# A change to a kernel

A Trainium2 kernel in raw Bass. Each change is traced through the code before it is run; then its result is given, and at the end why.

## The inputs

From the reference program:

~~~python
D_MODEL = 1024
BATCH = 1
SEQ = 512
DEPTH = 1
HEAD_DIM = 64
HEADS_PER_GROUP = D_MODEL // 2 // HEAD_DIM
ATTN_PATTERN = ((128, 1), (512, 4), (2048, 16))
N_ATTN_GROUPS = len(ATTN_PATTERN)
ATTN_WIDTH = HEADS_PER_GROUP * HEAD_DIM
QKV_GROUP_WIDTH = N_ATTN_GROUPS * ATTN_WIDTH
BLK = 128
SSM_WIDTH = D_MODEL // 2
SSM_GROUP = 16
SSM_GROUPS = SSM_WIDTH // SSM_GROUP
SSM_STATE = 64
DT_MIN = 1e-3
DT_MAX = 1e-1
D_FF = ((8 * D_MODEL + 3 * 256 - 1) // (3 * 256)) * 256
EPS = 1e-6
IN_COLS = 3 * QKV_GROUP_WIDTH + SSM_WIDTH + 2 * D_MODEL
SPLIT_POINTS = (QKV_GROUP_WIDTH, 2 * QKV_GROUP_WIDTH, 3 * QKV_GROUP_WIDTH,
                3 * QKV_GROUP_WIDTH + SSM_WIDTH, 3 * QKV_GROUP_WIDTH + SSM_WIDTH + D_MODEL)
kernel_name = "hybrid_gated_dilated_attn_s5_swiglu"
_drawn_inputs = setup_inputs
def setup_inputs(seed: int = 0) -> dict:
    key = jax.random.key(seed)
    ks = jax.random.split(key, 24)
    f32 = jnp.float32
    def normal(k, shape, scale):
        return jax.random.normal(k, shape, f32) * scale
    n_idx = jnp.arange(SSM_STATE, dtype=f32)
    return {
        "x": normal(ks[0], (BATCH, SEQ, D_MODEL), 1.0),
        "g_mix": 1.0 + normal(ks[1], (DEPTH, D_MODEL), 0.02),
        "w_in": normal(ks[2], (DEPTH, D_MODEL, IN_COLS), D_MODEL ** -0.5),
        "g_q": 1.0 + normal(ks[3], (DEPTH, HEAD_DIM), 0.02),
        "g_k": 1.0 + normal(ks[4], (DEPTH, HEAD_DIM), 0.02),
        "w_attn_proj": normal(ks[5], (DEPTH, ATTN_WIDTH, D_MODEL), ATTN_WIDTH ** -0.5),
        "lambda_re": -0.5 + normal(ks[6], (DEPTH, SSM_GROUPS, SSM_STATE), 0.01),
        "lambda_im": math.pi * n_idx + normal(ks[7], (DEPTH, SSM_GROUPS, SSM_STATE), 0.01),
        "log_dt": jax.random.uniform(ks[8], (DEPTH, SSM_GROUPS), f32, math.log(DT_MIN), math.log(DT_MAX)),
        "b_re": normal(ks[9], (DEPTH, SSM_GROUPS, SSM_STATE, SSM_GROUP), (2 * SSM_GROUP) ** -0.5),
        "b_im": normal(ks[10], (DEPTH, SSM_GROUPS, SSM_STATE, SSM_GROUP), (2 * SSM_GROUP) ** -0.5),
        "c_re": normal(ks[11], (DEPTH, SSM_GROUPS, SSM_GROUP, SSM_STATE), (2 * SSM_STATE) ** -0.5),
        "c_im": normal(ks[12], (DEPTH, SSM_GROUPS, SSM_GROUP, SSM_STATE), (2 * SSM_STATE) ** -0.5),
        "d_skip": normal(ks[13], (DEPTH, SSM_WIDTH), 1.0),
        "w_glu_a": normal(ks[14], (DEPTH, SSM_WIDTH, D_MODEL), SSM_WIDTH ** -0.5),
        "w_glu_b": normal(ks[15], (DEPTH, SSM_WIDTH, D_MODEL), SSM_WIDTH ** -0.5),
        "w_out": normal(ks[16], (DEPTH, D_MODEL, D_MODEL), D_MODEL ** -0.5),
        "g_ffn": 1.0 + normal(ks[17], (DEPTH, D_MODEL), 0.02),
        "w_ffn_gate": normal(ks[18], (DEPTH, D_MODEL, D_FF), D_MODEL ** -0.5),
        "w_ffn_up": normal(ks[19], (DEPTH, D_MODEL, D_FF), D_MODEL ** -0.5),
        "w_ffn_down": normal(ks[20], (DEPTH, D_FF, D_MODEL), D_FF ** -0.5),
    }
def setup_inputs(seed=0):
    import zlib
    import numpy as np
    out = dict(_drawn_inputs(seed))
    spreads = {}
    factors = {'g_mix': 8.0,
     'g_q': 8.0,
     'g_k': 8.0,
     'lambda_re': 64.0,
     'lambda_im': 39.088,
     'log_dt': 39.408,
     'b_re': 55.128,
     'b_im': 56.256,
     'c_re': 55.448,
     'c_im': 55.392,
     'g_ffn': 3.942}
    for name, (base, spread) in spreads.items():
        noise = np.random.default_rng([zlib.crc32(name.encode()), seed]).standard_normal(out[name].shape)
        drawn = base * np.exp(spread * noise) if base else spread * noise
        out[name] = __import__('jax').numpy.asarray(drawn.astype(out[name].dtype))
    for name, factor in factors.items():
        out[name] = (out[name] * factor).astype(out[name].dtype)
    return out
~~~

## The kernel

This version passes the check below. Parts that the changes do not touch are left out, as marked.

~~~python
from contextlib import ExitStack
import numpy as np
import concourse.bass as bass
from concourse import mybir
F32 = mybir.dt.float32
F32R = mybir.dt.float32r
ALU = mybir.AluOpType
ACT = mybir.ActivationFunctionType
AX_X = mybir.AxisListType.X
P = 128
SEQ = 512
DM = 1024
TB = SEQ // P
KT = DM // P
HD = 64
NPAIR = 4
AW = 512
FF = 2816
FT = FF // P
FB = FF // 256
EPS = 1e-6
NG = 32
NPR = NG // 2
CH = 16
CL = 8
NC = SEQ // CL
WRAW = 4
WSPL = 2
W_V0 = 0
W_U = W_V0 + 4
W_V1 = W_U + 4
W_QK = W_V1 + 4
W_V2 = W_QK + 24
W_GATE = W_V2 + 4
W_MIX = W_GATE + 16
W_OUT = W_MIX + 12
W_FFN = W_OUT + 8
W_DOWN = W_FFN + 4 * FB
W_END = W_DOWN + FT
TWO_PI = 6.283185307179586
# ... lines 41 to 43 left out
ROUND = 12582912.0
PI_BELOW = 3.1415925
NEG = -1.0e30
N_PARAMS = 3
PARAMS = 16 * N_PARAMS
SMALL = 3 + 2 * KT + CH + 4
def build(nc, t):
    with ExitStack() as ctx:
        sems = {}
        def sem(name):
            if name not in sems:
                sems[name] = ctx.enter_context(nc.semaphore(name))
            return sems[name]
        def sb(stack, name, shape, dt=F32):
            return stack.enter_context(nc.sbuf_tensor(name, shape, dt))
        hT_hi = sb(ctx, "hT_hi", [P, KT, SEQ], F32R)
        hT_lo = sb(ctx, "hT_lo", [P, KT, SEQ], F32R)
        w_raw = sb(ctx, "w_raw", [P, WRAW, 1024])
        w_hi = sb(ctx, "w_hi", [P, WSPL, 1024], F32R)
# ... lines 63 to 65 left out
        small = sb(ctx, "small", [P, SMALL])
        gmixT = small[:, 0:KT]
        gffnT = small[:, KT:2 * KT]
        eye16 = small[:, 2 * KT:2 * KT + CH]
        dsk = small[:, 2 * KT + CH:2 * KT + CH + 4]
        gqk = small[:, 2 * KT + CH + 4:SMALL]
        row_ss = sb(ctx, "row_ss", [P, TB])
        row_ss2 = sb(ctx, "row_ss2", [P, TB])
        row_r = sb(ctx, "row_r", [P, TB])
        minus_half = sb(ctx, "minus_half", [P, 1])
        ones = sb(ctx, "ones", [P, P])
        norm_row = sb(ctx, "norm_row", [P, TB])
        norm_all = sb(ctx, "norm_all", [P, SEQ])
        with nc.sbuf_tensor("early", [P, 34816], F32) as early:
            pass
        at = [0]
        def cut(arena, n, at=at):
            at[0] += n
            return arena[:, at[0] - n:at[0]]
        x_in_f = cut(early, TB * DM)
        zs = cut(early, 2 * TB * AW).rearrange("p (b m c) -> p b m c", b=2, m=TB)
# ... lines 87 to 103 left out
        z_r = cut(early, 32)
        z_t = cut(early, 32)
        zsq = cut(early, 2048)
        xt = x_in_f.rearrange("p (k t) -> p k t", k=KT)
        sq = zs.rearrange("p b m c -> p (b m c)")
        uT = x_in_f[:, 0:4 * SEQ].rearrange("p (m x) -> p m x", m=4)
        w1T = x_in_f.rearrange("p (r q x) -> p r q x", r=2, q=NPR)
        aB = aB_f.rearrange("p (r q k c) -> p r q k c", r=2, q=NPR, k=CL)
        toep = toep_f.rearrange("p (g x) -> p g x", g=NG)
        rot = rot_f.rearrange("p (r q c) -> p r q c", r=2, q=NPR)
        uc = uc_f.rearrange("p (g c) -> p g c", g=NG)
        m8row = m8row_f.rearrange("p (q c) -> p q c", q=NPR)
        ctr = ctr_f.rearrange("p (r q c) -> p r q c", r=2, q=NPR)
        bb = bb_f.rearrange("p (r q c) -> p r q c", r=2, q=NPR + 1)
        kall = kall_f[:, 0:512].rearrange("p (q x) -> p q x", q=4)
        bb2 = toep_f[:, 2560:2560 + 2 * NPR * 2 * CH].rearrange("p (r q h c) -> p r q h c", r=2, q=NPR, h=2)
        xst = x_in_f.rearrange("p (r q h c) -> p r q h c", r=2, q=NPR, h=2)
        turned = [aB_f[:, n * 1024:(n + 1) * 1024] for n in range(4)]
        ygelu = rot_f
        LR, LI, DT, ZR, ANG, KQ, RR, DEN, SQ, RD, MAG, M8, SIN, S2, COS, NR, T1, T2, CR, CI, ER, EI, FR, FI = range(24)
        sv = [states[:, n, :] for n in range(24)]
        late_stack = ExitStack()
        yT_hi = sb(late_stack, "yT_hi", [P, 4, SEQ], F32R)
        yT_lo = sb(late_stack, "yT_lo", [P, 4, SEQ], F32R)
        attn_stack = ExitStack()
        o_sum = sb(attn_stack, "o_sum", [P, NPAIR * 2, SEQ])
        attn_stack.close()
        aT_hi = sb(late_stack, "aT_hi", [P, 4, SEQ], F32R)
        aT_lo = sb(late_stack, "aT_lo", [P, 4, SEQ], F32R)
        late = sb(late_stack, "late", [P, 26624])
        late_stack.close()
        off = lambda a, n: late[:, a:a + n]
        zt = off(0, 3072).rearrange("p (s n c) -> p s n c", s=6, n=TB)
        V_AT, V_STEP = 3072, 12544
        vt = [off(V_AT + b * V_STEP, 1536).rearrange("p (g n c) -> p g n c", g=3, n=TB) for b in range(2)]
        qT = off(4608, 1536).rearrange("p (g t) -> p g t", g=3)
        kT = off(6144, 1536).rearrange("p (g t) -> p g t", g=3)
        negs = off(7680, 1024).rearrange("p (b k) -> p b k", b=2)
        prob = off(8704, 1024).rearrange("p (b k) -> p b k", b=2)
        probT = off(9728, 2048).rearrange("p (b k) -> p b k", b=4)
        ost = [off(25344 + 32 * b, 32).rearrange("p (s n h e) -> p s n h e", s=2, n=TB, h=2) for b in range(2)]
        stats = off(25408, 128).rearrange("p (s n c) -> p s n c", s=2, n=TB)
        stats_nat = off(25536, 64).rearrange("p (n c) -> p n c", n=TB)
        yT_raw = off(11808, 2048).rearrange("p (m x) -> p m x", m=4)
        gate = off(17152, 8192).rearrange("p (m t) -> p m t", m=16)
        a_raw = off(0, 2048).rearrange("p (m t) -> p m t", m=4)
        a_tmp = off(2048, 2048).rearrange("p (m t) -> p m t", m=4)
        shares = off(4096, 4096).rearrange("p (s n c) -> p s n c", s=2, n=TB)
        cmb = off(9728, 5 * 2 * 32).rearrange("p (x s n g) -> p x s n g", x=5, s=2, n=TB)
        sgb = off(13856, 2048).rearrange("p (m t) -> p m t", m=4)
        x1 = off(0, 4096).rearrange("p (n c) -> p n c", n=TB)
        xn2 = off(4096, 4096).rearrange("p (n c) -> p n c", n=TB)
        s_raw = off(8192, FT * SEQ).rearrange("p (m t) -> p m t", m=FT)
        sg = off(19456, 1024).rearrange("p (m t) -> p m t", m=2)
        oT = off(20480, 4096).rearrange("p (m t) -> p m t", m=KT)
        y_out = off(4096, 4096).rearrange("p (n c) -> p n c", n=TB)
        ps = ctx.enter_context(nc.psum_tensor("ps", [P, 8, 512], F32))
        z_d = nc.dram_tensor("z_d", (9, SEQ, AW), F32, kind="Internal").ap()
        u_d = nc.dram_tensor("u_d", (NG * CH, CL, NC), F32, kind="Internal").ap()
        k_d = nc.dram_tensor("k_d", (NG, CH, CL * CH), F32, kind="Internal").ap()
        y_d = nc.dram_tensor("y_d", (NG * CH, CL, NC), F32, kind="Internal").ap()
        o_d = nc.dram_tensor("o_d", (SEQ, 4 * NPAIR), F32, kind="Internal").ap()
        raw_landed = [sem(f"raw_landed{s}") for s in range(WRAW)]
        w_hi_done, w_lo_done = sem("w_hi_done"), sem("w_lo_done")
        gemm_steps = sem("gemm_steps")
        act_evac, dve_evac = sem("act_evac"), sem("dve_evac")
        misc_act, misc_dve = sem("misc_act"), sem("misc_dve")
        params_in = sem("params_in")
        xt_loaded = [sem(f"xt_loaded{n}") for n in range(TB)]
        gains_in, ident_in = sem("gains_in"), sem("ident_in")
        sq_done, sq_sum, norm_sums, norm_eps, norm_done = (
            sem("sq_done"), sem("sq_sum"), sem("norm_sums"), sem("norm_eps"), sem("norm_done"))
        norm_spread = sem("norm_spread")
        z_root, z_newton = sem("z_root"), sem("z_newton")
        zt_k_in, yT_in = sem("zt_k_in"), sem("yT_in")
        act_tab, dve_tab, pool_tab = sem("act_tab"), sem("dve_tab"), sem("pool_tab")
        sumsq_done, row_r_done, xn_done = sem("sumsq_done"), sem("row_r_done"), sem("xn_done")
        x_turned, hT_hi_done, hT_lo_done = sem("x_turned"), sem("hT_hi_done"), sem("hT_lo_done")
        u_stored, uc_loaded = sem("u_stored"), sem("uc_loaded")
        z_stored, z_sq, z_sum, z_scaled, z_step = sem("z_stored"), sem("z_sq"), sem("z_sum"), sem("z_scaled"), sem("z_step")
        w1_filled, kall_done, kall_out = sem("w1_filled"), sem("kall_done"), sem("kall_out")
        k_stored, toep_in, xst_zeroed = sem("k_stored"), sem("toep_in"), sem("xst_zeroed")
        s_done, scan_step, xst_done, y_done = sem("s_done"), sem("scan_step"), sem("xst_done"), sem("y_done")
        y_stored, yT_hi_done, yT_lo_done = sem("y_stored"), sem("yT_hi_done"), sem("yT_lo_done")
        zt_qk_in, zt_v_in = sem("zt_qk_in"), sem("zt_v_in")
        qk_turned, scores_done, prob_done, prob_turned, o_done = (
            sem("qk_turned"), sem("scores_done"), sem("prob_done"), sem("prob_turned"), sem("o_done"))
        stats_done, stats_out, stats_in = sem("stats_done"), sem("stats_out"), sem("stats_in")
        cmb_dve, cmb_act, shares_done, shares_wide, shares_spread, spread_used, a_done, aT_hi_done, aT_lo_done = (
            sem("cmb_dve"), sem("cmb_act"), sem("shares_done"), sem("shares_wide"), sem("shares_spread"), sem("spread_used"), sem("a_done"),
            sem("aT_hi_done"), sem("aT_lo_done"))
        glu_done, mix_mul, mix_done, mix_hi_done, mix_lo_done = (
            sem("glu_done"), sem("mix_mul"), sem("mix_done"), sem("mix_hi_done"), sem("mix_lo_done"))
        x1_in = sem("x1_in")
        s_raw_done, s_hi_done, s_lo_done = sem("mid_done"), sem("mid_hi_done"), sem("mid_lo_done")
        down_done, down_evac, out_turned, out_done, out_stored = (
            sem("down_done"), sem("down_evac"), sem("out_turned"), sem("out_done"), sem("out_stored"))
        MA_C, MA_W1, MA_K, MA_Y = 1, 5, 6, 10
        MD_W1, MD_S = 4, 5
        MA_PAIR, MD_PAIR = 11, 15
        MA_ATT, MD_ATT = MA_Y + NPAIR * MA_PAIR, MD_S + NPAIR * MD_PAIR
        def ma_probT(u):
            return 3 + u + 1
        def md_scores(u):
            return 3 + u + 1 + max(0, (u - 2) // 2)
        def md_out(n):
            return 3 + min(8, 2 * n + 4) + n + 1
        AE_U, DE_U = 0, 4
        AE_Z, DE_Z = AE_U + 18, DE_U + 18
        AE_G, DE_G = AE_Z + 16, DE_Z + 16
        AE_GLU, DE_GLU = AE_G + 8, DE_G + 8
        DE_MIX = DE_GLU + 8
        DE_OUT = DE_MIX + 8
        AE_F, DE_F = AE_GLU + 2 * FB, DE_OUT + 2 * FB
        def wait_apart(eng, *waits):
            values = [eng.to_reg(value) for _, value in waits]
            eng.wait_ge(params_in, PARAMS)
            for (s, _), value in zip(waits, values):
                eng.wait_ge(s, value)
        def store_z(eng, sec, par):
            eng.dma_start(z_d[bass.ds(sec, 1)].rearrange("s (m p) c -> p (s m) c", p=P),
                          zs[:, bass.ds(par, 1)].rearrange("p b m c -> p (b m) c")).then_inc(z_stored, 16)
        TAB = {}
        ctx.enter_context(nc.allow_non_contiguous_dma(reason="small parameters"))
        block = ctx.enter_context(nc.Block())
        def in_cols(cc):
            return lambda j, h: t["w_in"][bass.ds((2 * j + h) * P, P), bass.ds(cc * 512, 512)]
        def cols(w, c):
            return lambda j, h: w[(2 * j + h) * P:(2 * j + h + 1) * P, c * 512:(c + 1) * 512]
        @block.sync
        def _(sp):
            def load(w, j, src, slot=None):
                if not (isinstance(w, int) and w < WRAW):
                    sp.wait_ge(w_lo_done, w - WRAW + 1)
                for h in range(2):
                    sp.dma_start(w_raw[:, j % WRAW, h * 512:(h + 1) * 512], src(j, h)).then_inc(raw_landed[j % WRAW], 16)
            sp.dma_start(small[:, 0:SMALL - 1], t["small"]).then_inc(gains_in, 16)
            for j in range(4):
                sp.dma_start(xt[:, 2 * j:2 * j + 2], t["xt"][:, 2 * j:2 * j + 2]).then_inc(xt_loaded[j], 16)
                load(W_V0 + j, j, in_cols(6))
            pin = lambda dst, src: sp.dma_start(dst, src).then_inc(params_in, 16)
            pin(states[:, LR:DT + 1, :].rearrange("p n q -> p (n q)"), t["poles"])
# ... lines 246 to 274 left out
            def load_rows(sec, dst, i, done):
                src = z_d[sec][:, bass.ds(i * P, P)]
                if sec % 3 == 0:
                    sp.dma_start(dst.rearrange("p (n c) -> p n c", n=TB), src.rearrange("(n p) c -> p n c", p=P)
                                 ).then_inc(done, 16)
                else:
                    v = src.rearrange("(m a b) c -> a m b c", a=4, b=4)
                    for b in range(4):
                        sp.dma_start(dst[:, b * P:(b + 1) * P], v[:, :, b]).then_inc(done, 16)
            def load_pair(i, sections):
                for s in sections:
                    load_rows(s, off(s * 512, 512), i, zt_qk_in if s < 4 else zt_k_in)
            def load_values(i):
                for g in range(3):
                    load_rows(6 + g, late[:, bass.ds((i % 2) * V_STEP + (V_AT + g * 512), 512)], i, zt_v_in)
# ... lines 290 to 296 left out
            sp.wait_ge(z_stored, 16 * 9)
            load_values(0)
            sp.wait_ge(y_stored, 16 * CL)
            with sp.Fori(1, NPAIR) as i:
                load(W_GATE + 4 * i, 0, in_cols(i + 10))
                sp.wait_ge(qk_turned, 6 * i)
                load_pair(i, range(6))
                load(W_GATE + 4 * i + 1, 1, in_cols(i + 10))
                sp.wait_ge(o_done, 4 * i - 3)
                load_values(i)
                for j in range(2, 4):
                    load(W_GATE + 4 * i + j, j, in_cols(i + 10))
            w = W_MIX
            for mat, c in (("b", 0), ("a", 0), ("b", 1), ("a", 1), ("p", 0), ("p", 1)):
                src = t[{"b": "w_glu_b", "a": "w_glu_a", "p": "w_attn_proj"}[mat]]
                for j in range(2):
                    sp.wait_ge(w_lo_done, w - WRAW + 1)
                    for h in range(2):
                        sp.dma_start(w_raw[:, w % WRAW, h * 512:(h + 1) * 512],
                                     cols(src, c)(j, h)).then_inc(raw_landed[w % WRAW], 16)
                    w += 1
            for c in range(2):
                for j in range(4):
                    load(W_OUT + 4 * c + j, j, cols(t["w_out"], c))
                if c == 0:
                    sp.wait_ge(aT_lo_done, 4)
                    sp.dma_start(x1, t["x"].rearrange("b (n p) c -> p (b n) c", p=P)).then_inc(x1_in, 16)
            with sp.Fori(0, FB) as f:
                for j in range(4):
                    sp.wait_ge(w_lo_done, W_FFN - WRAW + 1 + j + 4 * f)
                    for h, name in enumerate(("w_ffn_gate", "w_ffn_up")):
                        sp.dma_start(w_raw[:, j, h * 512:(h + 1) * 512].rearrange("p (k c) -> p k c", k=2),
                                     t[name][2 * j * P:(2 * j + 2) * P, bass.ds(f * 256, 256)]
                                     .rearrange("(k p) c -> p k c", p=P)).then_inc(raw_landed[j], 16)
            def down(w, j, row):
                sp.wait_ge(w_lo_done, w - WRAW + 1)
                for h in range(2):
                    sp.dma_start(w_raw[:, j, h * 512:(h + 1) * 512],
                                 t["w_ffn_down"][bass.ds(row * P, P), h * 512:(h + 1) * 512]).then_inc(raw_landed[j], 16)
            with sp.Fori(0, FT // 4) as q:
                for j in range(4):
                    down(W_DOWN + j + 4 * q, j, q * 4 + j)
            for j in range(FT % 4):
                down(W_DOWN + FT // 4 * 4 + j, j, FT // 4 * 4 + j)
            for n in range(TB):
                sp.wait_ge(out_done, 2 * (n + 1))
                sp.dma_start(t["out"][0, n * P:(n + 1) * P, :], y_out[:, n]).then_inc(out_stored, 16)
            sp.wait_ge(out_stored, 16 * TB)
        @block.gpsimd
        def _(pool):
            n_tab = [0]
            def tab(ins):
                n_tab[0] += 1
                ins.then_inc(pool_tab, 1)
                pool.wait_ge(pool_tab, n_tab[0])
            def tt(out, a, b, op):
                tab(pool.tensor_tensor(out, a, b, op))
            def cmul(out_r, out_i, ar, ai, br, bi, tmp):
                tt(out_r, ar, br, ALU.mult)
                tt(tmp, ai, bi, ALU.mult)
                tt(out_r, out_r, tmp, ALU.subtract)
                tt(out_i, ar, bi, ALU.mult)
                tt(tmp, ai, br, ALU.mult)
                tt(out_i, out_i, tmp, ALU.add)
            tab(pool.memset(minus_half[:, :], -0.5))
            tab(pool.memset(ones[:, :], 1.0))
            def row_root(n):
                ss = row_ss[:, n:n + 1]
                tab(pool.tensor_scalar(ss, ss, 1.0 / DM, EPS, ALU.mult, ALU.add))
                pool.tensor_tensor(row_r[:, n:n + 1], ss, minus_half[:, 0:1], ALU.pow).then_inc(row_r_done, 1)
            for half in range(2):
                at = half * 2048
                pool.wait_ge(sq_done, half + 1)
                tt(sq[:, at:at + 1024], sq[:, at:at + 1024], sq[:, at + 1024:at + 2048], ALU.add)
                tt(sq[:, at:at + 512], sq[:, at:at + 512], sq[:, at + 512:at + 1024], ALU.add)
            pool.tensor_tensor(sq[:, 0:512], sq[:, 0:512], sq[:, 2048:2560], ALU.add).then_inc(sq_sum, 1)
            tab(pool.memset(bb_f, 0.0))
            pool.wait_ge(norm_eps, 1)
            pool.tensor_tensor(norm_row[:, :], norm_row[:, :], minus_half[:, 0:1].to_broadcast([P, TB]), ALU.pow
                               ).then_inc(norm_done, 1)
            pool.wait_ge(act_tab, 5)
            pool.wait_ge(dve_tab, 14)
            pool.wait_ge(params_in, PARAMS)
            tt(sv[COS], sv[S2], sv[S2], ALU.mult)
            tab(pool.tensor_scalar(sv[COS], sv[COS], -2.0, 1.0, ALU.mult, ALU.add))
            tab(pool.memset(apw[:, 0, 0, :], 1.0))
            tab(pool.memset(apw[:, 1, 0, :], 0.0))
            tt(apw[:, 0, 1, :], sv[MAG], sv[COS], ALU.mult)
            tt(apw[:, 1, 1, :], sv[MAG], sv[SIN], ALU.mult)
            tab(pool.tensor_scalar(sv[NR], apw[:, 0, 1, :], -1.0, None, ALU.add))
            tt(sv[T1], sv[NR], sv[LR], ALU.mult)
            tt(sv[T2], apw[:, 1, 1, :], sv[LI], ALU.mult)
            tt(sv[T1], sv[T1], sv[T2], ALU.add)
            tt(sv[CR], sv[T1], sv[RD], ALU.mult)
            tt(sv[T1], apw[:, 1, 1, :], sv[LR], ALU.mult)
            tt(sv[T2], sv[NR], sv[LI], ALU.mult)
            tt(sv[T1], sv[T1], sv[T2], ALU.subtract)
            tt(sv[CI], sv[T1], sv[RD], ALU.mult)
            over_ch = lambda a: a.unsqueeze(2).to_broadcast([P, NPR, CH])
            cmul(bb[:, 0, 0:NPR, :], bb[:, 1, 0:NPR, :], bnat[:, 0], bnat[:, 1], over_ch(sv[CR]), over_ch(sv[CI]),
                 toep_f[:, 0:NPR * CH].rearrange("p (q c) -> p q c", q=NPR))
            for k, n in ((1, 1), (2, 2), (4, 4)):
                at_k = lambda r: apw[:, r, k:k + 1, :].to_broadcast([P, n, NPR])
                cmul(apw[:, 0, k + 1:k + 1 + n, :], apw[:, 1, k + 1:k + 1 + n, :],
                     apw[:, 0, 1:1 + n, :], apw[:, 1, 1:1 + n, :], at_k(0), at_k(1),
                     toep_f[:, 0:n * NPR].rearrange("p (k q) -> p k q", k=n))
            tab(pool.tensor_scalar(apn, apw[:, 1], -1.0, None, ALU.mult))
            for_k = lambda a, n: a[:, 0:n, :].rearrange("p k q -> p q k").unsqueeze(3).to_broadcast([P, NPR, n, CH])
            for_c = lambda a, n: a.unsqueeze(2).to_broadcast([P, NPR, n, CH])
            tmp = lambda n: toep_f[:, 0:NPR * n * CH].rearrange("p (q k c) -> p q k c", q=NPR, k=n)
            cmul(aB[:, 0], aB[:, 1], for_k(apw[:, 0], CL), for_k(apw[:, 1], CL),
                 for_c(bb[:, 0, 0:NPR], CL), for_c(bb[:, 1, 0:NPR], CL), tmp(CL))
            pool.wait_ge(misc_act, MA_C)
            cmul(ca[:, 0], ca[:, 1], for_k(apw[:, 0], CL + 1), for_k(apn, CL + 1),
                 for_c(ctr[:, 0], CL + 1), for_c(ctr[:, 1], CL + 1), tmp(CL + 1))
            tab(pool.memset(bb2, 0.0))
            for h in range(2):
                rows = slice(64 * h, 64 * h + 64)
                tab(pool.tensor_copy(bb2[rows, :, :, h, :], bb[rows, :, 0:NPR, :]))
            TAB["ca"] = n_tab[0]
            small = sv[T1]
            cmul(sv[ER], sv[EI], sv[COS], sv[SIN], sv[COS], sv[SIN], small)
            cmul(sv[FR], sv[FI], sv[ER], sv[EI], sv[ER], sv[EI], small)
            cmul(sv[ER], sv[EI], sv[FR], sv[FI], sv[FR], sv[FI], small)
            tab(pool.memset(rot[:, 0, :, 0:1], 1.0))
            tab(pool.memset(rot[:, 1, :, 0:1], 0.0))
            n = 1
            while n < NC:
                by = lambda a: a.unsqueeze(2).to_broadcast([P, NPR, n])
                cmul(rot[:, 0, :, n:2 * n], rot[:, 1, :, n:2 * n], rot[:, 0, :, 0:n], rot[:, 1, :, 0:n],
                     by(sv[ER]), by(sv[EI]), spare[:, 0:NPR * n].rearrange("p (q c) -> p q c", q=NPR))
                cmul(sv[FR], sv[FI], sv[ER], sv[EI], sv[ER], sv[EI], small)
                tab(pool.tensor_copy(sv[ER], sv[FR]))
                tab(pool.tensor_copy(sv[EI], sv[FI]))
                n *= 2
            tab(pool.tensor_copy(m8row, sv[M8].unsqueeze(2).to_broadcast([P, NPR, NC])))
            tab(pool.memset(m8row[:, :, 0:1], 0.0))
            TAB["all"] = n_tab[0]
            pool.wait_ge(kall_out, 1)
            for q in range(4):
                pool.dma_start(k_d.rearrange("(r q h) c x -> q (h c) r x", r=4, q=4)[q],
                               kall[32 * q:32 * q + 32]).then_inc(k_stored, 16)
            tab(pool.memset(toep_f, 0.0))
            pool.wait_ge(k_stored, 64)
            kg = k_d.rearrange("g c x -> c g x")
            for j in range(CL):
# ... lines 443 to 466 left out
            for n in range(TB):
                pool.wait_ge(sumsq_done, TB + n + 1)
                tt(row_ss[:, n:n + 1], row_ss[:, n:n + 1], row_ss2[:, n:n + 1], ALU.add)
                row_root(n)
        def rounder(act):
            def hi(w, j):
                act.wait_ge(raw_landed[j % WRAW], (w - j % WRAW) // WRAW * 32 + 32 if isinstance(w, int)
                            else 8 * (w - j % WRAW) + 32)
                if not (isinstance(w, int) and w < WSPL):
                    act.wait_ge(gemm_steps, 4 * w - 4)
                nc.scalar.activation(w_hi[:, j % WSPL], w_raw[:, j % WRAW], ACT.Copy).then_inc(w_hi_done, 1)
            return hi
        def subtracter(dve):
            def lo(w, j):
                dve.wait_ge(w_hi_done, w + 1)
                nc.vector.tensor_tensor(w_lo[:, j % WSPL], w_raw[:, j % WRAW], w_hi[:, j % WSPL].bitcast(F32),
                                        ALU.subtract).then_inc(w_lo_done, 1)
            return lo
        @block.scalar
        def _(act):
            hi = rounder(act)
            def evac(out, m, w_last, func=ACT.Copy):
                act.wait_ge(gemm_steps, 4 * w_last + m + 1)
                nc.scalar.activation(out, ps[:, m], func).then_inc(act_evac, 1)
            def evac_rows(out, m, w_last):
                act.wait_ge(gemm_steps, 4 * w_last + m + 1)
                nc.scalar.activation(out, ps[:, m], ACT.Copy, scale=norm_row[:, m:m + 1]).then_inc(act_evac, 1)
            def squares(half):
                nc.scalar.activation(sq[:, half * 2048:half * 2048 + 2048], x_in_f[:, half * 2048:half * 2048 + 2048],
                                     ACT.Square).then_inc(sq_done, 1)
            act.wait_ge(gains_in, 16)
            for j in range(4):
# ... lines 499 to 505 left out
            def gained(g):
                for k in range(KT):
                    act.wait_ge(x_turned, k + 1)
                    nc.scalar.activation(hT_hi[:, k], ps[:, k], ACT.Copy, scale=g[:, k:k + 1]).then_inc(hT_hi_done, 1)
# ... lines 510 to 520 left out
            nc.scalar.activation(ctr_f[:, 256:512], ctr_f[:, 256:512], ACT.Copy, scale=-1.0).then_inc(misc_act, 1)
            act.wait_ge(norm_done, 1)
            for m in (0, 2):
                evac_rows(zs[:, 0, m], m, W_V0 + 3)
            for j in range(1, 5):
                hi(W_U + j, j)
            def z_squares(c):
                act.wait_ge(act_evac, AE_Z - 12 + 2 * c)
                act.wait_ge(dve_evac, DE_Z - 12 + 2 * c)
                if not isinstance(c, int) or c > 0:
                    wait_apart(act, (z_sum, c))
                zc = zs[:, bass.ds(c % 2, 1)].rearrange("p b m c -> p (b m c)")
                nc.scalar.activation(zsq[:, 0:2048], zc, ACT.Square).then_inc(z_sq, 1)
            def z_roots(c):
                wait_apart(act, (z_sum, c + 1))
                nc.scalar.activation(z_r, z_r, ACT.Sqrt).then_inc(z_root, 1)
            def z_leaves(c):
                wait_apart(act, (z_stored, 16 * c + 32), (z_scaled, c + 1))
                store_z(act, c, c % 2)
# ... lines 540 to 556 left out
            for m in (0, 2):
                evac_rows(zs[:, 1, m], m, W_V1 + 3)
            z_chunk(W_QK, 0, True)
            z_chunk(W_QK, 1, False)
            act.wait_ge(uc_loaded, 16 * CL)
# ... lines 562 to 611 left out
            def widened():
                act.wait_ge(shares_done, 1)
                for k in range(2):
                    nc.scalar.activation(shares[:, k].rearrange("p n (g e) -> p (n g) e", e=HD),
                                         cmb[:, 4, k].rearrange("p n g -> p (n g)").unsqueeze(2).to_broadcast([P, 32, HD]),
                                         ACT.Copy).then_inc(shares_wide, 1)
# ... lines 618 to 646 left out
            def half_squares(c, sums):
                for n in range(TB):
                    act.wait_ge(dve_evac, DE_MIX + 4 * c + n + 1)
                    at = slice(c * 512, (c + 1) * 512)
                    nc.scalar.activation(xn2[:, n, at], x1[:, n, at], ACT.Square, accum_out=sums[:, n:n + 1]
                                         ).then_inc(sumsq_done, 1)
            for j in range(1, 6):
# ... lines 654 to 659 left out
            def silus(f):
                for j in range(1, 5):
                    hi(W_FFN + j + 4 * f, j)
                for m in range(2):
                    act.wait_ge(s_raw_done, 2 * f + m + 1)
                    evac(sg[:, m], m, W_FFN + 3 + 4 * f, ACT.Silu)
            def mid_hi(row, j, q):
                act.wait_ge(gemm_steps, 4 * (W_DOWN + j - 1) + 4 * q if isinstance(q, int) else 4 * (W_DOWN + j - 1) + 4 * q)
                nc.scalar.activation(yT_hi[:, j % 2], s_raw[:, bass.ds(row, 1)].rearrange("p b c -> p (b c)"),
                                     ACT.Copy).then_inc(s_hi_done, 1)
# ... lines 670 to 682 left out
        def _(dve):
            lo = subtracter(dve)
            V = nc.vector
            n_tab = [0]
            def tab(ins):
                n_tab[0] += 1
                ins.then_inc(dve_tab, 1)
                dve.wait_ge(dve_tab, n_tab[0])
            def turn_lo(g):
                for k in range(KT):
                    dve.wait_ge(hT_hi_done, KT + k + 1)
                    V.scalar_tensor_tensor(out=hT_lo[:, k], in0=ps[:, k], scalar=g[:, k:k + 1],
                                           in1=hT_hi[:, k].bitcast(F32), op0=ALU.mult, op1=ALU.subtract
                                           ).then_inc(hT_lo_done, 1)
            def evac_rows(out, m, w_last):
                dve.wait_ge(gemm_steps, 4 * w_last + m + 1)
                V.tensor_scalar(out, ps[:, m], norm_row[:, m:m + 1], None, ALU.mult).then_inc(dve_evac, 1)
# ... lines 700 to 724 left out
            V.tensor_tensor(dadd, eye16[:, :].unsqueeze(1).to_broadcast([P, 4, CH]),
                            dsk.unsqueeze(2).to_broadcast([P, 4, CH]), ALU.mult).then_inc(dve_tab, 1)
            dve.wait_ge(norm_sums, 1)
            V.tensor_scalar(norm_row[:, :], ps[:, 6, 0:2 * TB].rearrange("p (n e) -> p n e", e=2)[:, :, 0], 1.0 / DM, EPS,
                            ALU.mult, ALU.add).then_inc(norm_eps, 1)
            lo(W_U, 0)
            dve.wait_ge(norm_done, 1)
            for m in (1, 3):
                evac_rows(zs[:, 0, m], m, W_V0 + 3)
            dve.wait_ge(norm_spread, 1)
            V.tensor_copy(norm_all[:, :], ps[:, 7]).then_inc(norm_eps, 1)
            for j in range(1, 5):
                lo(W_U + j, j)
            dve.wait_ge(norm_eps, 2)
            for m in range(4):
                dve.wait_ge(gemm_steps, 4 * (W_U + 3) + m + 1)
# ... lines 741 to 747 left out
            def z_sums(c):
                dve.wait_ge(z_sq, c + 1)
                V.tensor_reduce(z_ss, zsq[:, 0:2048].rearrange("p (g e) -> p g e", e=HD), AX_X, ALU.add).then_inc(z_step, 1)
                dve.wait_ge(z_step, 2 * c + 1)
                V.tensor_scalar(z_ss, z_ss, 1.0 / HD, EPS, ALU.mult, ALU.add).then_inc(z_step, 1)
                dve.wait_ge(z_step, 2 * c + 2)
                V.reciprocal(z_r, z_ss).then_inc(z_sum, 1)
            def z_scale(c):
                zh = zs[:, bass.ds(c % 2, 1)].rearrange("p b m (g e) -> p (b m g) e", e=HD)
                wait_apart(dve, (z_root, c + 1))
                V.tensor_tensor(z_t, z_r, z_r, ALU.mult).then_inc(z_newton, 1)
                dve.wait_ge(z_newton, 4 * c + 1)
                V.tensor_tensor(z_t, z_t, z_ss, ALU.mult).then_inc(z_newton, 1)
                dve.wait_ge(z_newton, 4 * c + 2)
                V.tensor_scalar(z_t, z_t, -0.5, 1.5, ALU.mult, ALU.add).then_inc(z_newton, 1)
                dve.wait_ge(z_newton, 4 * c + 3)
                V.tensor_tensor(z_r, z_r, z_t, ALU.mult).then_inc(z_newton, 1)
                dve.wait_ge(z_newton, 4 * c + 4)
                V.tensor_tensor(zh, zh, z_r.unsqueeze(2).to_broadcast([P, 32, HD]), ALU.mult).then_inc(z_scaled, 1)
            def z_chunk(c, first=False, also=()):
# ... lines 768 to 780 left out
                for m in (1, 3):
                    evac_rows(zs[:, bass.ds(c % 2, 1), m].rearrange("p b c -> p (b c)"), m, W_QK + 4 * c + 3)
            z_chunk(0, True)
            z_chunk(1)
            dve.wait_ge(uc_loaded, 16 * CL)
# ... lines 786 to 795 left out
            n_scan = [0]
            def scan(ins, sync=True):
                n_scan[0] += 1
                ins.then_inc(scan_step, 1)
                if sync:
                    dve.wait_ge(scan_step, n_scan[0])
# ... lines 802 to 808 left out
            def to_states(r, half_step, op):
                for h in range(2):
                    rows = slice(64 * h, 64 * h + 64)
                    ins = V.tensor_tensor(xst[rows, r, :, h, 1:NC], cut_c(turned[r])[rows], cut_c(tmp)[rows], op)
                    if r == 0 or h == 0:
                        half_step(ins)
                    else:
                        ins.then_inc(xst_done, 1)
            def turn_re():
                dve.wait_ge(s_done, 1)
                dve.wait_ge(pool_tab, TAB["all"])
                dve.wait_ge(k_stored, 64)
                scan(V.tensor_tensor(zr, s_re, r_re, ALU.mult), False)
                scan(V.tensor_tensor(tmp, s_im, r_im, ALU.mult))
                scan(V.tensor_tensor(zr, zr, tmp, ALU.add))
            def turn_im():
                scan(V.tensor_tensor(zi, s_im, r_re, ALU.mult), False)
                V.tensor_tensor(tmp, s_re, r_im, ALU.mult).then_inc(misc_dve, 1)
                dve.wait_ge(misc_dve, MD_S)
                dve.wait_ge(scan_step, n_scan[0])
                scan(V.tensor_tensor(zi, zi, tmp, ALU.subtract))
            def scan_re():
                scan(V.tensor_tensor_scan(yr, m8row_f, zr, 0.0, ALU.mult, ALU.add))
            def scan_im():
                scan(V.tensor_tensor_scan(yi, m8row_f, zi, 0.0, ALU.mult, ALU.add))
            def back_re():
                dve.wait_ge(xst_zeroed, 1)
                scan(V.tensor_tensor(cut_c(zr), cut_c(yr), cut_c(r_re), ALU.mult), False)
                scan(V.tensor_tensor(cut_c(tmp), cut_c(yi), cut_c(r_im), ALU.mult))
                to_states(0, scan, ALU.subtract)
            def back_im():
                scan(V.tensor_tensor(cut_c(zi), cut_c(yi), cut_c(r_re), ALU.mult), False)
                scan(V.tensor_tensor(cut_c(tmp), cut_c(yr), cut_c(r_im), ALU.mult))
                to_states(1, scan, ALU.add)
# ... lines 843 to 845 left out
            def add_o(i, n):
                V.tensor_copy(o_sum[:, bass.ds(2 * i, 1), n * P:(n + 1) * P].rearrange("p b t -> p (b t)"), ps[:, 7, 0:P])
                V.tensor_copy(o_sum[:, bass.ds(2 * i + 1, 1)].rearrange("p o (x y b) -> p (o b) y x", y=4, b=4)[:, n],
                              ps[:, 7, P:2 * P].rearrange("p (y x) -> p y x", y=4)).then_inc(misc_dve, 1)
# ... lines 850 to 886 left out
            n_cmb = [0]
            def step(ins, sync=True):
                n_cmb[0] += 1
                ins.then_inc(cmb_dve, 1)
                if sync:
                    dve.wait_ge(cmb_dve, n_cmb[0])
# ... lines 893 to 906 left out
            def combined(i):
                dve.wait_ge(shares_spread, 2 * i + 2)
                V.tensor_tensor(a_raw[:, i], o_sum[:, 2 * i], ps[:, 4 + 2 * (i % 2)], ALU.mult)
                V.tensor_tensor(a_tmp[:, i], o_sum[:, 2 * i + 1], ps[:, 5 + 2 * (i % 2)], ALU.mult).then_inc(spread_used, 1)
                dve.wait_ge(spread_used, i + 1)
                V.tensor_tensor(a_raw[:, i], a_raw[:, i], a_tmp[:, i], ALU.add).then_inc(a_done, 1)
            def gated(c, w):
                for m in range(4):
                    dve.wait_ge(gemm_steps, 4 * (w + 3) + m + 1)
                    dve.wait_ge(act_evac, AE_G + 4 * c + m + 1)
                    V.tensor_tensor(sgb[:, m], sgb[:, m], ps[:, m], ALU.mult).then_inc(dve_evac, 1)
# ... lines 918 to 953 left out
            def normalised(n):
                dve.wait_ge(row_r_done, n + 1)
                V.tensor_scalar(xn2[:, n], x1[:, n], row_r[:, n:n + 1], None, ALU.mult).then_inc(xn_done, 1)
# ... lines 957 to 971 left out
            def swiglu(f):
                for j in range(1, 5):
                    lo(W_FFN + j + 4 * f, j)
                for m in range(2):
                    dve.wait_ge(act_evac, AE_GLU + m + 1 + 2 * f)
                    dve.wait_ge(gemm_steps, 4 * (W_FFN + 3) + 2 + m + 1 + 16 * f)
                    V.tensor_tensor(s_raw[:, bass.ds(f * 2 + m, 1)].rearrange("p b c -> p (b c)"), sg[:, m],
                                    ps[:, 2 + m], ALU.mult).then_inc(s_raw_done, 1)
            def mid_lo(row, j):
                dve.wait_ge(s_hi_done, row + 1)
                V.tensor_tensor(yT_lo[:, j % 2], s_raw[:, bass.ds(row, 1)].rearrange("p b c -> p (b c)"),
                                yT_hi[:, j % 2].bitcast(F32), ALU.subtract).then_inc(s_lo_done, 1)
            with dve.Fori(0, FB - 1) as f:
                swiglu(f)
            mid_lo(0, 0)
            swiglu(FB - 1)
            dve.wait_ge(s_raw_done, 2 + 2 * FB)
            with dve.Fori(0, FT // 4) as q:
                for j in range(1, 5):
                    lo(W_DOWN + j + 4 * q, j)
                    mid_lo(q * 4 + j, j)
            lo(W_END - 1, 1)
            mid_lo(FT - 1, 1)
            for m in range(2 * TB):
                dve.wait_ge(down_done, m + 1)
                at = slice(m % 2 * 512, (m % 2 + 1) * 512)
                V.tensor_tensor(y_out[:, m // 2, at], x1[:, m // 2, at], ps[:, m], ALU.add).then_inc(out_done, 1)
        @block.tensor
        def _(pe):
            T = nc.tensor
            def products(w, j, first, last, operands, bank_free, ready=None, bank0=0):
                for m in range(4):
                    if m == 0:
                        pe.wait_ge(w_lo_done, w + 1)
                    if first:
                        bank_free(m)
                    if ready:
                        ready(m)
                    for h in range(2):
                        for k, (a, b) in enumerate(((0, 0), (1, 0), (0, 1))):
                            lhsT, rhs = operands(m, h, (w_hi, w_lo)[b][:, j % WSPL, h * 512:(h + 1) * 512], a)
                            ins = T.matmul(ps[:, bank0 + m], lhsT, rhs, start=first and h == 0 and k == 0,
                                           stop=last and h == 1 and k == 2)
                    ins.then_inc(gemm_steps, 1)
                    yield
            def by_token(acts, j):
                return lambda m, h, w, a: (acts[a][:, 2 * j + h, m * P:(m + 1) * P], w)
            def by_feature(acts, j):
                return lambda m, h, w, a: (w[:, m * P:(m + 1) * P], acts[a][:, 2 * j + h, :])
            def columns(w0, n, how, acts, bank_free, ready=None, bank0=0):
                for j in range(n):
                    jj = j if not isinstance(w0, int) else w0 + j
                    yield from products(w0 + j, jj, j == 0, j == n - 1, how(acts, j), bank_free,
                                        ready and (lambda m, j=j: ready(j, m)), bank0)
            def split_rows(done, base):
                def ready(j, m):
                    if m == 0:
                        pe.wait_ge(done, base + 2 * j + 2)
                return ready
            def turned_rows(base, j, m):
                if m == 0:
                    pe.wait_ge(hT_lo_done, base + 2 * j + 2)
                elif j == 0 and m >= 2:
                    pe.wait_ge(hT_lo_done, base + m + 1)
            def run(gen):
                for _ in gen:
                    pass
            h_acts, y_acts, a_acts = (hT_hi, hT_lo), (yT_hi, yT_lo), (aT_hi, aT_lo)
            def rows_turned(src):
                for n in range(TB):
                    pe.wait_ge(xn_done, n + 1)
                    for k in range(KT):
                        ins = T.transpose(ps[:, k, n * P:(n + 1) * P], src[:, n, k * P:(k + 1) * P], ident[:, :])
                        if n == TB - 1:
                            ins.then_inc(x_turned, 1)
            def gained_rows(j, m):
                if m == 0:
                    pe.wait_ge(hT_lo_done, 2 * j + 2)
            v0 = columns(W_V0, 4, by_token, h_acts, lambda m: None, gained_rows)
            for _ in range(13):
                next(v0)
            pe.wait_ge(sq_sum, 1)
            for n in range(TB):
                ins = T.matmul(ps[:, 6, 2 * n:2 * n + 2], sq[:, n * P:(n + 1) * P], ones[:, 0:2], start=True, stop=True)
            ins.then_inc(norm_sums, 1)
            run(v0)
            pe.wait_ge(ident_in, 16)
            pe.wait_ge(norm_done, 1)
            for n in range(TB):
                ins = T.matmul(ps[:, 7, n * P:(n + 1) * P], norm_row[:, n:n + 1].to_broadcast([P, P]), ident[:, :],
                               start=True, stop=True)
            ins.then_inc(norm_spread, 1)
            def sums_read(m):
                if m >= 2:
                    pe.wait_ge(norm_eps, m - 1)
            run(columns(W_U, 4, by_feature, h_acts, sums_read, None, 4))
            def alternating(a0, d0):
                def free(m):
                    pe.wait_ge(act_evac if m % 2 == 0 else dve_evac, (a0 if m % 2 == 0 else d0) + m // 2 + 1)
                return free
            run(columns(W_V1, 4, by_token, h_acts, alternating(0, 0)))
            with pe.Fori(0, 2) as c:
                run(columns(W_QK + 4 * c, 4, by_token, h_acts, alternating(AE_U + 2 + 2 * c, DE_U + 2 + 2 * c)))
            pe.wait_ge(pool_tab, TAB["ca"])
            pe.wait_ge(misc_act, MA_C)
            pe.wait_ge(dve_evac, DE_U + 2)
            for f in range(8):
                if f >= 4:
                    pe.wait_ge(misc_act if f % 2 == 0 else misc_dve, (MA_C if f % 2 == 0 else 0) + (f - 4) // 2 + 1)
                for x in range(4):
                    ins = T.transpose(ps[:, 4 + f % 4, x * P:(x + 1) * P],
                                      aB[:, f // 4, f % 4 * 4 + x].rearrange("p k c -> p (k c)"), ident[:, :])
                ins.then_inc(w1_filled, 1)
            pe.wait_ge(misc_act, MA_C + 3)
            for q in range(NPR):
                for r in range(2):
                    ins = T.matmul(ps[32 * (q % 4):32 * (q % 4) + 32, 4, q // 4 * P:(q // 4 + 1) * P],
                                   bb2[:, r, q].rearrange("p h c -> p (h c)"),
                                   ca[:, r, q, 0:CL].rearrange("p k c -> p (k c)"), start=r == 0, stop=r == 1)
            ins.then_inc(kall_done, 1)
            with pe.Fori(2, 4) as c:
                run(columns(W_QK + 4 * c, 4, by_token, h_acts, alternating(AE_U + 2 + 2 * c, DE_U + 2 + 2 * c)))
            pe.wait_ge(uc_loaded, 16 * CL)
            pe.wait_ge(misc_act, MA_K)
            pe.wait_ge(misc_dve, MD_W1)
            for r in range(2):
                for q in range(NPR):
                    for h in range(2):
                        ins = T.matmul(ps[64 * h:64 * h + 64, 4 + 2 * r + q // 8, q % 8 * NC:(q % 8 + 1) * NC],
                                       w1T[:, r, q, 64 * h:64 * h + 64], uc[:, 2 * q + h], start=True, stop=True)
            ins.then_inc(s_done, 1)
            with pe.Fori(4, 7) as c:
                run(columns(W_QK + 4 * c, 4, by_token, h_acts, alternating(AE_U + 2 + 2 * c, DE_U + 2 + 2 * c)))
            pe.wait_ge(xst_done, 1)
            pe.wait_ge(toep_in, 16 * CL)
            for q in range(NPR):
                out = ps[:, 4 + q // 4, q % 4 * 2 * NC:(q % 4 + 1) * 2 * NC]
                for r in range(2):
                    T.matmul(out, ca[:, r, q, 1:CL + 1].rearrange("p k c -> p (k c)"),
                             xst[:, r, q].rearrange("p h c -> p (h c)"), start=r == 0, stop=r == 1)
                for h in range(2):
                    ins = T.matmul(out[:, h * NC:(h + 1) * NC], toep[:, 2 * q + h], uc[:, 2 * q + h], start=False,
                                   stop=True, skip_group_check=True)
                if q % 4 == 3:
                    ins.then_inc(y_done, 1)
            def scores(i, n):
                heads = (slice(0, 64), slice(64, 128))
                k0 = 0 if n else P
                q = slice(n * P, (n + 1) * P)
                for h in range(2):
                    if n:
                        pe.wait_ge(misc_dve, MD_S + md_scores(2 * n - 2 + h) + MD_PAIR * i)
                    T.matmul(ps[:, 4 + h, k0:256], qT[heads[h], 0, q], kT[heads[h], 0, n * P - P + k0:n * P + P],
                             start=True, stop=True)
                for g in (1, 2):
                    for h in range(2):
                        ins = T.matmul(ps[:, 4 + h, (g + 1) * P:(g + 2) * P], qT[heads[h], g, q], kT[heads[h], g, q],
                                       start=True, stop=True)
                        if g == 2:
                            ins.then_inc(scores_done, 1)
            def turn_prob(i, u):
                pe.wait_ge(prob_done, 8 * i + u + 1)
                if u:
                    pe.wait_ge(misc_act, MA_Y + ma_probT(u - 1) + MA_PAIR * i)
                for x in range(0 if u // 2 else 1, 4):
                    ins = T.transpose(ps[:, 6, x * P:(x + 1) * P], prob[:, u % 2, x * P:(x + 1) * P], ident[:, :])
                ins.then_inc(prob_turned, 1)
# ... lines 1139 to 1159 left out
                    def gate_bank_free(m):
                        pe.wait_ge(dve_evac, DE_Z - 3 + m + 4 * i)
# ... lines 1162 to 1188 left out
            def by_act(a0):
                return lambda m: pe.wait_ge(act_evac, a0 + m + 1)
            def by_dve(d0):
                return lambda m: pe.wait_ge(dve_evac, d0 + m + 1)
# ... lines 1193 to 1199 left out
            def spread(i):
                if i >= 2:
                    pe.wait_ge(spread_used, i - 1)
                for s in range(2):
                    for n in range(TB):
                        ins = T.transpose(ps[:, 4 + 2 * (i % 2) + s, n * P:(n + 1) * P],
                                          shares[:, s, n, i * P:(i + 1) * P], ident[:, :])
                    ins.then_inc(shares_spread, 1)
# ... lines 1208 to 1222 left out
            with pe.Fori(0, FB) as f:
                for j in range(4):
                    w = W_FFN + j + 4 * f
                    pe.wait_ge(w_lo_done, w + 1)
                    for m in range(4):
                        if j == 0:
                            if m < 2:
                                pe.wait_ge(act_evac, AE_GLU - 1 + m + 2 * f)
                            else:
                                pe.wait_ge(s_raw_done, 2 * f + m - 1)
                        turned_rows(KT, j, m)
                        for h in range(2):
                            for k, (a, b) in enumerate(((0, 0), (1, 0), (0, 1))):
# ... lines 1236 to 1240 left out
            def down(w, j, row, first, last):
                pe.wait_ge(w_lo_done, w + 1)
                pe.wait_ge(s_lo_done, row + 1)
                for m in ((4, 5, 6, 7, 0, 1, 2, 3) if first else range(2 * TB)):
# ... lines 1245 to 1254 left out
                    elif m % 2:
                        ins.then_inc(gemm_steps, 1)
            down(W_DOWN, 0, 0, True, False)
            with pe.Fori(0, (FT - 2) // 4) as q:
                for j in range(1, 5):
                    down(W_DOWN + j + 4 * q, j, q * 4 + j, False, False)
            down(W_END - 1, 1, FT - 1, False, True)
def constants():
    q = np.arange(P)[:, None]
    k = np.arange(P)[None, :]
    tq, tk = 4 * (q % 32) + q // 32, 4 * (k % 32) + k // 32
    allowed = [k >= q, k <= q, tk <= tq, (q // 32 == k // 32) & (k <= q)]
    masks = np.concatenate([np.where(a, 0.0, NEG) for a in allowed], axis=1).astype(np.float32)
    return {"masks": masks, "ident": np.eye(P, dtype=np.float32)}
def parameters(p):
    by_state = lambda a: a[0].reshape(NPR, 2, 64).transpose(1, 2, 0).reshape(P, NPR)
    b_tile = lambda a: a[0].reshape(NPR, 2, 64, CH).transpose(1, 2, 0, 3).reshape(P, NPR * CH)
    c_tile = lambda a: a[0].reshape(NPR, 2, CH, 64).transpose(1, 3, 0, 2).reshape(P, NPR * CH)
    by_tile = lambda a: a[0].reshape(KT, P).T
    log_dt = np.repeat(p["log_dt"][0].reshape(NPR, 2).T, 64, axis=0)
    eye16 = np.tile(np.eye(CH, dtype=np.float32), (P // CH, 1))
    gains = [np.tile(p[name].reshape(HD, 1), (2, 1)) for name in ("g_q", "g_k")]
    x_rows = p["x"][0].T.reshape(KT, P, SEQ).transpose(1, 0, 2)
    return {"xt": x_rows, "poles": np.concatenate([by_state(p["lambda_re"]), by_state(p["lambda_im"]), log_dt], axis=1),
            "bc": np.concatenate([c_tile(p["c_re"]), c_tile(p["c_im"]), b_tile(p["b_re"]), b_tile(p["b_im"])], axis=1),
            "small": np.concatenate([by_tile(p["g_mix"]), by_tile(p["g_ffn"]), eye16, p["d_skip"][0].reshape(4, P).T, *gains],
                                    axis=1)}
def kernel(**inputs):
# ... lines 1283 to 1288 left out
    for name, a in {**large, **parameters(inputs), **constants()}.items():
# ... lines 1290 to 1293 left out
        dram[name] = nc.dram_tensor("in_" + name, a.shape, mybir.dt.from_np(a.dtype), kind="ExternalInput").ap()
    dram["out"] = nc.dram_tensor("out_0", (1, SEQ, DM), F32, kind="ExternalOutput").ap()
# ... lines 1296 to 1299 left out
~~~

## The check

Each version is built for the chip and then run in the instruction-level simulator with its race detector on. The run must end, and the outputs must be finite and agree with the reference within bounds. A version can fail by a data race, a semaphore race, a deadlock, NaN or inf, wrong values, a read of memory that it has not written, or a refusal by the build. The simulator fills memory that was never written with NaN and refuses most reads of bytes that still belong to an earlier tile.

## Change 1, to the kernel above

~~~diff
--- before.py
+++ after.py
@@ -171,8 +171,8 @@
         params_in = sem("params_in")
         xt_loaded = [sem(f"xt_loaded{n}") for n in range(TB)]
         gains_in, ident_in = sem("gains_in"), sem("ident_in")
-        sq_done, sq_sum, norm_sums, norm_eps, norm_done = (
-            sem("sq_done"), sem("sq_sum"), sem("norm_sums"), sem("norm_eps"), sem("norm_done"))
+        sq_done, norm_sums, norm_eps, norm_done = (
+            sem("sq_done"), sem("norm_sums"), sem("norm_eps"), sem("norm_done"))
         norm_spread = sem("norm_spread")
         z_root, z_newton = sem("z_root"), sem("z_newton")
         zt_k_in, yT_in = sem("zt_k_in"), sem("yT_in")
@@ -364,12 +364,6 @@
                 ss = row_ss[:, n:n + 1]
                 tab(pool.tensor_scalar(ss, ss, 1.0 / DM, EPS, ALU.mult, ALU.add))
                 pool.tensor_tensor(row_r[:, n:n + 1], ss, minus_half[:, 0:1], ALU.pow).then_inc(row_r_done, 1)
-            for half in range(2):
-                at = half * 2048
-                pool.wait_ge(sq_done, half + 1)
-                tt(sq[:, at:at + 1024], sq[:, at:at + 1024], sq[:, at + 1024:at + 2048], ALU.add)
-                tt(sq[:, at:at + 512], sq[:, at:at + 512], sq[:, at + 512:at + 1024], ALU.add)
-            pool.tensor_tensor(sq[:, 0:512], sq[:, 0:512], sq[:, 2048:2560], ALU.add).then_inc(sq_sum, 1)
             tab(pool.memset(bb_f, 0.0))
             pool.wait_ge(norm_eps, 1)
             pool.tensor_tensor(norm_row[:, :], norm_row[:, :], minus_half[:, 0:1].to_broadcast([P, TB]), ALU.pow
@@ -1050,9 +1044,12 @@
             v0 = columns(W_V0, 4, by_token, h_acts, lambda m: None, gained_rows)
             for _ in range(13):
                 next(v0)
-            pe.wait_ge(sq_sum, 1)
+            pe.wait_ge(pool_tab, 2)
+            pe.wait_ge(sq_done, 2)
             for n in range(TB):
-                ins = T.matmul(ps[:, 6, 2 * n:2 * n + 2], sq[:, n * P:(n + 1) * P], ones[:, 0:2], start=True, stop=True)
+                for k in range(KT):
+                    ins = T.matmul(ps[:, 6, 2 * n:2 * n + 2], sq[:, k * SEQ + n * P:k * SEQ + (n + 1) * P], ones[:, 0:2],
+                                   start=k == 0, stop=k == KT - 1)
             ins.then_inc(norm_sums, 1)
             run(v0)
             pe.wait_ge(ident_in, 16)
~~~

### Trace

1. Diff by hunk.
 - Hunk 1 drops the name `sq_sum` and its semaphore; `sq_done`, `norm_sums`, `norm_eps` and `norm_done` stay.
 - Hunk 2 removes GpSimd's wait on `sq_done` for each half, four `tt` adds inside `sq`, and the final add that incremented `sq_sum`. The `tab(pool.memset(bb_f, 0.0))` now directly follows the two opening memsets.
 - Hunk 3 replaces PE's `pe.wait_ge(sq_sum, 1)` by waits for `pool_tab` 2 and `sq_done` 2. It also turns 4 matmuls into 4 × 8 accumulating matmuls, reading all of `sq` and writing `ps` bank 6, columns 0 to 7.

2. Indices of the new reads. `sq` is `zs` flattened: 2 × 4 × 512 = 4096 columns. ACT's `squares(half)` writes columns half·2048 to half·2048 + 2047 from the same columns of `x_in_f`. With `xt` viewed as `(k t)`, column k·512 + t holds the square of feature tile k at token t.
 - n=0, k=0 reads 0:128.
 - n=1, k=4 reads 2176:2304, which is tile 4, tokens 128 to 255.
 - n=3, k=7 reads 3584 + 384 = 3968 to 4096, exactly the end.
 All 4096 columns are read once, and none lies outside.

3. Arithmetic. Each matmul computes `lhsT.T @ rhs`, so output row t at column 2n is the sum over 128 partitions of the squares. Eight of them give the sum over 1024 features. The old adds folded tiles 0 to 3 and then 4 to 7 into columns 0:512 before one matmul, which gives the same sum. DVE reads `ps[:, 6, 0:2 * TB]` as `(n e)` with e=0, columns 0, 2, 4, 6, and multiplies by `1.0 / DM`. The scale therefore remains right. Only the fp32 summation order differs.

4. Do the accumulation flags survive four groups in one bank? The Trainium skill's PSUM page states that a first matmul clears the written bits of the whole 2 KiB bank on the quadrants it writes, without touching data, and that two groups open at once would damage each other.
 - n=0: k=0 has `start=True`, k=1..6 neither, k=7 `stop=True`. Columns 0:2 are complete.
 - n=1: k=0 clears the bank's bits, but group 0 has no later add. Its data stays.
 - n=3: the same on columns 6:8, with `ins` left at k=7.
 The groups are strictly sequential because k is the inner loop. Each later k finds its columns' bits set and adds.

5. Could the open `v0` groups be damaged? Thirteen `next(v0)` calls cover j=0, 1, 2 with m=0..3, and j=3 with m=0. Banks 1, 2 and 3 still await their j=3 products, while bank 0 is finished. The inserted matmuls address bank 6 only, so their clears never reach banks 0 to 3. PE's next `products` step reloads its operands as before. At this point no printed engine reads bank 6: the DVE read waits on `norm_sums`, and the `W_U` columns with `bank0=4` come after.

6. Is `ones` ready? GpSimd's order is `tab(pool.memset(minus_half...))`, giving `pool_tab` 1, then `tab(pool.memset(ones...))`, giving 2. `tab` waits after each, so value 2 means that both have completed. The third increment is the `bb_f` memset, which is later on the same engine and issued only after 2 was reached. Value 2 cannot be met by another increment. `pe.wait_ge(pool_tab, 2)` therefore covers `ones[:, 0:2]`, which the old chain covered through `sq_sum`.

7. Is `sq` ready? Each `squares` call attaches `sq_done` to its activation. The printed incrementer is ACT alone, once per half, and ACT is strict FIFO by the skill. Value 2 needs both completions, and it is the final value. PE thus sees columns 0:4096 written. No GpSimd write into `sq` remains that could run beside these reads.

8. Who overwrites `sq` next, and is that held behind 32 reads instead of 4? `evac_rows(zs[:, 0, m], ...)` on ACT waits `norm_done` 1, and DVE waits the same. `norm_done` follows GpSimd's `norm_eps` 1, which follows DVE's `norm_sums` 1. That increment is on the 32nd matmul. The TensorE page states that matmuls complete in program order, so it covers all earlier ones. Columns 2048:4096, formerly read by GpSimd, are now also read by PE; they are `zs[:, 1, ...]`, written after `W_V1`, later on the same engines behind `norm_done`. No overwrite can pass a read.

9. Does a dropped GpSimd wait leave `x_in_f` exposed? Its ACT reads for squaring end before `sq_done` 2. `uT` occupies `x_in_f[:, 0:2048]`, and the printed U evacuation on DVE waits on `gemm_steps` from `W_U`; PE issues those products after its own `sq_done` wait, and DVE has also passed `norm_sums`. The later W1 fill also lies beyond these steps. The order formerly carried through GpSimd now goes straight through PE.

10. What else did the removed GpSimd waits order? The `bb_f` memset can now run at once. `bb_f` is its own cut of `early`, apart from `zs` and `x_in_f`; its cut line is left out. The printed `bb` uses are GpSimd's own, later under `tab`. The next instruction, the `pow` on `norm_row`, waits `norm_eps` 1, produced after the DVE write. It also reads `minus_half`, settled by `tab`. The parameter tables keep their explicit waits: `act_tab` 5, `dve_tab` 14, `params_in` 48.

11. Counts. Four `tab` increments disappear: two `tt` calls in each of two halves. Printed consumers of late `pool_tab` values use `TAB["ca"]` and `TAB["all"]`, which are read from `n_tab[0]` while the GpSimd body is traced. Both shift down by 4 together with the real increments. The scalar, vector and tensor bodies come after that body in the file. `pool_tab` 2 comes before the removed calls, so it is unaffected.

12. Is there a new cycle? PE stops after product 13 for ACT's squares; before, it stopped at the same place for GpSimd, which itself waited for `sq_done` 2. PE's dependence on ACT is therefore not new, and the dependence on GpSimd is now weaker. GpSimd reaches `pool_tab` 2 with no foreign wait. In turn `norm_sums`, `norm_eps`, `norm_done` and `norm_spread` follow one direction.

13. Legality. `sq` and `ones` are both F32 in SBUF, starting at partition 0 with 128 rows. The stationary operand is 128 columns, the moving one is 2, and the output is 2 fp32 columns of one bank. These are the shapes of the earlier matmul. Nothing grows in SBUF, and one semaphore is freed. No printed line still names `sq_sum`.

14. Weighing. No fault is found. The riskiest new access is PE reading `sq[:, 2048:4096]`, written by ACT's second `squares`; `pe.wait_ge(sq_done, 2)` closes it, while the `norm_sums` to `norm_done` chain closes its overwrite. The accumulation across k is closed by `start=k == 0` with groups in sequence. The remaining doubt is confined to left-out lines. The forecast is a pass.

Verdict before the run: it passes the check (chance of passing: 94 in 100).

### Result

The version passed the check. It also gave the right result on a Trainium2 chip.

## Why change 1 passed

A near version failed with a data race:

~~~text
RaceCondition: Single-core race (core 0)
READ(ones) without proper synchronization with prior op WRITE(ones) which is Pool instruction #6, but this READ is only synchronized with Pool instructions through #4.
Prior Instruction I-705 :  PL Memset wait:S[pool_tab]>=1 out=[dt.float32@ones_set:[[128, 128], [1, 128]]] mode=Const constant=1065353216  update:S[pool_tab]++1
Current Instruction I-3492 :  PE Matmult wait:S[sq_done]>=2 out=[dt.float32@ps_set+3072:[[4096, 128], [1, 2]]] in=[dt.float32@ones_set:[[128, 128], [1, 2]], dt.float32@early_set+4096:[[34816, 128], [1, 128]]] start_tensor_calc=True stop_tensor_calc=False tile_size=(128, 128) tile_position=(0, 0) 
~~~

From that version to this one:

~~~diff
--- before.py
+++ after.py
@@ -1045,4 +1045,5 @@
             for _ in range(13):
                 next(v0)
+            pe.wait_ge(pool_tab, 2)
             pe.wait_ge(sq_done, 2)
             for n in range(TB):
~~~

The easiest place to break was `ones`. GpSimd fills it with `tab(pool.memset(ones[:, :], 1.0))`, and PE reads `ones[:, 0:2]`. Before the change PE waited on `sq_sum`, whose increment came on GpSimd after that memset and its `tab` wait, so one semaphore covered both `sq` and `ones`. The change removes that chain; `sq_done` comes from ACT and says nothing about GpSimd's memset.

The line that keeps it right is `pe.wait_ge(pool_tab, 2)`: the `minus_half` memset gives 1, the `ones` memset gives 2. The near version lacks only this line. Its message names the pair: the Pool Memset that writes `ones_set` with `update:S[pool_tab]++1`, and the PE Matmult with only `wait:S[sq_done]>=2`, reading `ones_set` and `early_set+4096`. PE was synchronized with Pool only through #4, while the write is #6.

The rule comes from the code and the message, and the skill's overview agrees: engines run in parallel and synchronize only through semaphores.

The squares are covered by `pe.wait_ge(sq_done, 2)`. The eight-step sums hold because k is the inner loop, so a later `start=k == 0` clears only bits of finished groups in bank 6. The run on the chip gave the right result as well.

The trace in hindsight. The forecast was right. Step 6 decided it: it counted `pool_tab` to 2 and tied that value to the `ones` memset, exactly the pair in the near version's message. Recounted: 13 products end at j=3, m=0; the last slice is 3968 to 4096; four `tab` increments disappear; 32 matmuls replace 4. Step 14 ranked the second half of `sq` as riskiest, while the near version broke on `ones`. Step 9, on the W1 fill, and step 10, on the place of `bb_f`, leaned on left-out lines; the pass shows no race there in the simulator.

To carry over. When a change removes a middle engine's step and its semaphore, list every buffer the consumer reads that this semaphore also covered, constants such as `ones` included, and find a wait on each writer.
